# A change to a kernel

A Trainium2 kernel in raw Bass. Each change is traced through the code before it is run; then its result is given, and at the end why.

## The inputs

From the reference program:

~~~python
D_MODEL = 1024
BATCH = 1
SEQ = 1024
DEPTH = 1
DEC_BATCH = 1
DEC_SEQ = 64
PAST_LEN = 512
CHUNK = 64
D_MIX = D_MODEL
D_SSM = D_MIX // 2
D_CONV = D_MIX - D_SSM
SSM_GROUP = 16
N_SSM_GROUPS = D_SSM // SSM_GROUP
SSM_STATE = 64
CONV_WIDTH = 3
CONV_HEADS = 8
D_PROJ = D_SSM + 3 * D_CONV
N_EXPERTS = 64
TOP_K = 6
N_EXPERT_GROUPS = 8
TOPK_GROUPS = 4
D_EXPERT = 256
D_SHARED = D_EXPERT
ROUTED_SCALE = 2.5
MOE_BLOCK = 128
DEEPNORM_ALPHA = (2.0 * DEPTH) ** 0.25
DEEPNORM_BETA = (8.0 * DEPTH) ** -0.25
LN_EPS = 1e-5
RMS_EPS = 1e-6
kernel_name = 'hybrid_s5_shortconv_moe_stream'
~~~

The reference program's inputs, by name, type and shape:

~~~text
x_prompt: float32 [1, 1024, 1024]
x_sample: float32 [1, 64, 1024]
state_ssm_re: float32 [1, 1, 32, 64]
state_ssm_im: float32 [1, 1, 32, 64]
cache_conv: float32 [1, 1, 2, 512]
ln_in_g: float32 [1024]
ln_in_b: float32 [1024]
w_in: float32 [1, 1024, 2048]
lam_re: float32 [1, 32, 64]
lam_im: float32 [1, 32, 64]
log_dt: float32 [1, 32]
ssm_b_re: float32 [1, 32, 64, 16]
ssm_b_im: float32 [1, 32, 64, 16]
ssm_c_re: float32 [1, 32, 16, 64]
ssm_c_im: float32 [1, 32, 16, 64]
ssm_d: float32 [1, 512]
w_glu: float32 [1, 512, 512]
b_glu: float32 [1, 512]
conv_w: float32 [1, 3, 512]
beta_ssm: float32 [1, 512]
beta_conv: float32 [1, 512]
w_out: float32 [1, 1024, 1024]
ln1_g: float32 [1, 1024]
ln1_b: float32 [1, 1024]
w_router: float32 [1, 1024, 64]
router_bias: float32 [1, 64]
w_gate: float32 [1, 64, 1024, 256]
w_up: float32 [1, 64, 1024, 256]
w_down: float32 [1, 64, 256, 1024]
ws_gate: float32 [1, 1024, 256]
ws_up: float32 [1, 1024, 256]
ws_down: float32 [1, 256, 1024]
ln2_g: float32 [1, 1024]
ln2_b: float32 [1, 1024]
~~~

## The kernel

This version passes the check below. Parts that the changes do not touch are left out, as marked.

~~~python
from contextlib import ExitStack
import numpy as np
import concourse.bass as bass
from concourse import mybir
ALU = mybir.AluOpType
ACT = mybir.ActivationFunctionType
F32 = mybir.dt.float32
F32R = mybir.dt.float32r
I32 = mybir.dt.int32
BF16 = mybir.dt.bfloat16
P = 128
D = 1024
KD = D // P
# ... lines 14 to 16 left out
N_TILES = (N_TOK + P - 1) // P
# ... lines 18 to 21 left out
GROUPS = 32
GC = 16
STATE = 64
GT = P // GC
T = 8
NK = N_TOK // T
NKP = N_PROMPT // T
N_EXP = 64
N_EGRP = 8
TOP_GROUPS = 4
TOP_K = 6
# ... lines 33 to 36 left out
DN_SLOTS = 2
# ... lines 38 to 44 left out
ALPHA = 2.0 ** 0.25
# ... lines 46 to 57 left out
    def link(ins, sem=own):
        count[sem] = count.get(sem, 0) + 1
        ins.then_inc(sem, 1)
        eng.wait_ge(sem, count[sem])
# ... lines 62 to 70 left out
    def sb(self, name, shape, dt=F32, side=None):
        return self.ctx.enter_context(self.nc.sbuf_tensor(f"{self.stage}_{name}", shape, dt, side=side))
    def ps(self, name, shape, dt=F32):
        return self.ctx.enter_context(self.nc.psum_tensor(f"{self.stage}_{name}", shape, dt))
    def sem(self, name):
        self.sems.append(self.nc.alloc_semaphore(f"{self.stage}_{name}"))
        return self.sems[-1]
# ... lines 78 to 81 left out
def trunk_stage(nc, io, keep, co):
    with ExitStack() as ctx:
        m = Pools(nc, ctx, "trunk")
        x = m.sb("x", [P, N_TILES, D])
        lng, lnb = m.sb("lng", [P, D]), m.sb("lnb", [P, D])
# ... lines 87 to 95 left out
        par = m.sb("par", [P, 5, GROUPS])
# ... lines 97 to 148 left out
        def _(act):
# ... lines 150 to 166 left out
            def turned(i):
                for half in range(2):
# ... lines 169 to 171 left out
                    act.activation(keep.hT[:, 4 * half:4 * half + 4, i * P:i * P + w],
                                   pst[:, n % 4, :, 0:w], ACT.Copy).then_inc(s_ev, 1)
# ... lines 174 to 183 left out
            for k, dst in enumerate((co.cs, co.csw)):
                act.wait_ge(s_part, 2 + k)
                act.activation(dst[:, :], pso[:, 1 + k, :], ACT.Copy)
        @block.gpsimd
        def _(pool):
# ... lines 189 to 191 left out
            link(pool.affine_select(out=keep.ident[:, :], in_=ones_sq[:, :], compare_op=ALU.is_equal, fill=0.0,
                                    base=0, pattern=[[-1, P]], channel_multiplier=1))
# ... lines 194 to 197 left out
            link(pool.iota(fill_i[:, :], pattern=[[1, per_part]], base=ROWS, channel_multiplier=0))
# ... lines 199 to 210 left out
            link(pool.tensor_tensor(co.bbsw[:, :, :], tb_sw[:, 0], tb_sw[:, 1], ALU.subtract))
# ... lines 212 to 235 left out
        def _(v):
            link = chain(v, s_v)
            tt, ts, stt = v.tensor_tensor, v.tensor_scalar, v.scalar_tensor_tensor
            def cmul(outr, outi, ar, ai, br, bi, tmp):
# ... lines 240 to 243 left out
                tt(outr, tmp[0], tmp[1], ALU.subtract)
# ... lines 245 to 263 left out
            for k in range(2):
# ... lines 265 to 267 left out
                link(ts(n, n, ROUND, None, ALU.subtract))
# ... lines 269 to 330 left out
            link(tt(tmp[2], tmp[3], tmp[2], ALU.subtract))
# ... lines 332 to 352 left out
            link(tt(co.ah0[:, :], tmp[0], tmp[1], ALU.subtract))
# ... lines 354 to 356 left out
def mixing_stage(nc, io, keep, co):
    with ExitStack() as ctx:
        m = Pools(nc, ctx, "mix")
        RING = IN_RING
# ... lines 361 to 388 left out
        sb = m.ps("ssm", [P, 4, 512])
# ... lines 390 to 399 left out
        s_cvout, s_fin, s_finp, s_finc, s_out = m.sem("cvout"), m.sem("fin"), m.sem("finp"), m.sem("finc"), m.sem("out")
# ... lines 401 to 420 left out
        def _(sp):
# ... lines 422 to 468 left out
            for k, (re, im) in enumerate(((io.out_ssm_re_p, io.out_ssm_im_p), (io.out_ssm_re_s, io.out_ssm_im_s))):
                sp.dma_start(re[0, 0], fo[:, k, 0:STATE]).then_inc(s_out, 16)
                sp.dma_start(im[0, 0], fo[:, k, STATE:P]).then_inc(s_out, 16)
                n_out += 2
            sp.wait_ge(s_out, 16 * n_out)
# ... lines 474 to 476 left out
        def _(act):
            n = 0
            for kind, c in order:
                if kind in ("u", "v", "gb"):
                    for (lo, ln) in TOK_CHUNKS:
# ... lines 482 to 495 left out
                        act.activation(dst, src, ACT.Copy).then_inc(s_pact, 1)
                if kind == "T":
                    if c:
                        act.wait_ge(s_bu, 3 * c)
                    for h in range(2):
                        act.wait_ge(s_bpt, 2 * c + h + 1)
                        src = sb[:, h, :].rearrange("p (g q) -> p g q", g=4)
                        act.activation(bt[:, 4 * h:4 * h + 4, :], src, ACT.Copy).then_inc(s_bt, 1)
                        act.activation(btsw[:, 4 * h:4 * h + 4, 0:64], src[:, :, 64:128], ACT.Copy).then_inc(s_bt, 1)
                        act.activation(btsw[:, 4 * h:4 * h + 4, 64:128], src[:, :, 0:64], ACT.Copy).then_inc(s_bt, 1)
                if kind == "Y":
                    if c:
                        act.wait_ge(s_yout, 16 * T * c)
                    for j, (g0, gn) in enumerate(TRIPLES):
                        act.wait_ge(s_y, 3 * c + j + 1)
                        act.activation(y[:, g0:g0 + gn, :], sb[:, j, 0:gn * NK].rearrange("p (g k) -> p g k", g=gn),
                                       ACT.Copy).then_inc(s_yev, 1)
        @block.gpsimd
        def _(pool):
            link = chain(pool, s_g)
            def product(outr, outi, ar, ai, br, bi, t):
# ... lines 517 to 520 left out
                link(pool.tensor_tensor(outr, t[0], t[1], ALU.subtract))
# ... lines 522 to 547 left out
            link(pool.affine_select(out=swap[:, :], in_=swap[:, :], compare_op=ALU.not_equal, fill=-1.0,
                                    base=-64, pattern=[[-1, P]], channel_multiplier=1))
            link(pool.affine_select(out=swap[:, :], in_=swap[:, :], compare_op=ALU.not_equal, fill=1.0,
                                    base=64, pattern=[[-1, P]], channel_multiplier=1))
# ... lines 552 to 562 left out
            for c in range(KH):
# ... lines 564 to 570 left out
                for lvl in range(7):
# ... lines 572 to 576 left out
                    link(pool.tensor_tensor(cos[:, :, n:2 * n], a, b, ALU.subtract))
# ... lines 578 to 586 left out
        def _(pe):
            pn = 0
            for kind, c in order:
                if kind in column:
                    i = tiles.index((kind, c))
                    pe.wait_ge(s_w[i % RING], 16 * (i // RING + 1))
                    for lo, ln in TOK_CHUNKS:
                        if pn >= 3:
                            pe.wait_ge(*emptied[pn - 3])
                        for k in range(KD):
                            mm = pe.matmul(proj[:, pn % 3, 0:ln], win[:, i % RING, k, :], hT[:, k, lo:lo + ln],
                                           start=(k == 0), stop=(k == KD - 1))
                        mm.then_inc(s_proj, 1)
# ... lines 600 to 608 left out
                if kind == "S":
                    pe.wait_ge(s_c, c + 1)
                    for h in range(2):
                        for q in range(4):
                            gi = 4 * h + q
                            mm = pe.matmul(sb[0:GC, 2 + h, q * P:(q + 1) * P], co.bb[:, GT * c + gi, :],
                                           c1[:, gi, 0:T * GC], start=True, stop=True)
                    mm.then_inc(s_k, 1)
                    pe.wait_ge(s_bt, 6 * (c + 1))
                    pe.wait_ge(s_uin, 16 * T * (c + 1))
                    for j, (g0, gn) in enumerate(TRIPLES):
# ... lines 620 to 627 left out
                        for q in range(gn):
                            mm = pe.matmul(sb[:, b, q * NK:(q + 1) * NK], btsw[:, g0 + q, :], u[:, g0 + q, :],
                                           start=True, stop=True)
                        mm.then_inc(s_bu, 1)
                if kind == "Y":
                    pe.wait_ge(s_toep, 16 * T * (c + 1))
                    pe.wait_ge(s_rot, c + 1)
                    for j, (g0, gn) in enumerate(TRIPLES):
                        for q in range(gn):
# ... lines 637 to 639 left out
                            mm = pe.matmul(o, c2[:, gi, :], hs[:, gi, :], start=False, stop=True)
                        mm.then_inc(s_y, 1)
            pe.wait_ge(s_fin, KH)
            for k in range(2):
                pe.matmul(misc[0:GROUPS, k * P:(k + 1) * P], fin[:, k, 0, :], keep.ident[:, :], start=True, stop=False)
                mm = pe.matmul(misc[0:GROUPS, k * P:(k + 1) * P], fin[:, k, 1, :], swap[:, :], start=False, stop=True)
            mm.then_inc(s_finp, 1)
        @block.vector
        def _(v):
# ... lines 649 to 652 left out
            def coefficients(c):
# ... lines 654 to 662 left out
                link(tt(bp[:, :, :].rearrange("p g (s c) -> p g s c", c=GC), a, b, ALU.subtract), s_bp)
# ... lines 664 to 673 left out
                link(tt(c2[:, :, :].rearrange("p g (s c) -> p g s c", c=GC), a, b, ALU.subtract), s_c)
# ... lines 675 to 757 left out
def output_stage(nc, io, keep, rt):
    with ExitStack() as ctx:
# ... lines 760 to 762 left out
        w.dn_h, w.dn_l = m.sb("wd_h", [P, 2, D], F32R), m.sb("wd_l", [P, 2, D], F32R)
        w.eps = m.sb("eps", [P, 2])
        w.rr = m.sb("rr", [P, N_TILES, 2])
        with ExitStack() as early:
            a = Pools(nc, early, "out")
            w.out_h, w.out_l = (a.sb(n, [P, KD, D], F32R, "right") for n in ("wo_h", "wo_l"))
            gate_stage(nc, io, keep, w)
        rt.raw_up = rt.pool.sb("raw_up", [P, UP_SLOTS, 2, KD, D_EXP], F32, "right")
        rt.raw_dn = rt.pool.sb("raw_dn", [P, DN_SLOTS, 2, D], F32, "right")
        project_stage(nc, io, keep, w, rt)
def gate_stage(nc, io, keep, w):
    with ExitStack() as ctx:
# ... lines 775 to 783 left out
        raw = m.sb("raw", [P, 3, D])
# ... lines 785 to 802 left out
        def place(j):
            kind, k = PIECES[j]
            at = raw[:, j % 3, :]
            if kind == "out":
                return at, w.out_h[:, k, :], w.out_l[:, k, :]
            if kind == "dn":
                return at, w.dn_h[:, k, :], w.dn_l[:, k, :]
            pair = slice(2 * k, 2 * k + 2)
            return at.rearrange("p (k n) -> p k n", k=2), w.in_h[:, pair, :], w.in_l[:, pair, :]
# ... lines 812 to 814 left out
        def _(sp):
# ... lines 816 to 821 left out
            for j, (kind, k) in enumerate(PIECES):
# ... lines 823 to 827 left out
                at = place(j)[0]
# ... lines 829 to 835 left out
        def _(act):
# ... lines 837 to 850 left out
            def high(j):
                at, hi, _ = place(j)
                act.wait_ge(s_raw[j % 3], 16 * loads(j))
                scale = beta[:, j:j + 1] if PIECES[j][0] == "out" else 1.0
                act.activation(hi, at, ACT.Copy, scale=scale).then_inc(s_high, 1)
# ... lines 856 to 872 left out
        def _(pool):
# ... lines 874 to 886 left out
            for j in range(DVE_PIECES, len(PIECES)):
                at, hi, lo = place(j)
                pool.wait_ge(s_high, j + 1)
                pool.tensor_tensor(lo, at, hi.bitcast(F32), ALU.subtract).then_inc(s_low_pool, 1)
        @block.tensor
        def _(pe):
            def squares(part, tiles):
                for i in tiles:
                    mm = pe.matmul(pm[:, 2 * i + part:2 * i + part + 1], ssq[:, part, i * P:(i + 1) * P], ones[:, :],
                                   start=True, stop=True)
                return mm
# ... lines 898 to 900 left out
            for n, (ch, mo) in enumerate(glu):
# ... lines 902 to 904 left out
                for k in range(KH):
                    mm = pe.matmul(pl[:, n % 4, 0:ln], w_glu[:, k, mo * P:(mo + 1) * P],
                                   gn[:, k, lo:lo + ln], start=(k == 0), stop=(k == KH - 1))
                mm.then_inc(s_glu, 1)
# ... lines 909 to 917 left out
        def _(v):
# ... lines 919 to 930 left out
            def low(j):
                at, hi, lo = place(j)
                v.wait_ge(s_high, j + 1)
                if PIECES[j][0] == "out":
                    stt(out=lo, in0=at, scalar=beta[:, j:j + 1], in1=hi.bitcast(F32), op0=ALU.mult,
                        op1=ALU.subtract).then_inc(s_low_dve, 1)
                else:
                    tt(lo, at, hi.bitcast(F32), ALU.subtract).then_inc(s_low_dve, 1)
# ... lines 939 to 946 left out
                        low(j)
            add_square(len(glu) - 1)
            v.wait_ge(s_rt, 1)
            link(v.reciprocal(w.rr[:, :, :], w.rr[:, :, :]))
def project_stage(nc, io, keep, w, rt):
    with ExitStack() as ctx:
        m = Pools(nc, ctx, "proj")
        gT, ycT = keep.gT, keep.ycT
# ... lines 955 to 961 stand in the diff
        rs = m.sb("rs", [P, 2])
        hid_h, hid_l = m.sb("hid_h", [P, 2, P], F32R), m.sb("hid_l", [P, 2, P], F32R)
        NE, NG = N_EXP, N_EGRP
        sg, hid = res[:, 0:D_EXP], res[:, D_EXP:2 * D_EXP]
        lists = res[:, 512:512 + 2 * P].rearrange("p (s w) -> p s w", w=2)
        nblk, ends, cmp, one_e = (res[:, 768 + k * NE:768 + (k + 1) * NE] for k in range(4))
# ... lines 968 to 974 stand in the diff
        g8 = m.sb("g8", [P, NG, 8])
        gs, gl = m.sb("gs", [P, NG + TOP_GROUPS]), m.sb("gl", [P, NG + TOP_GROUPS])
        top_g, top_e, pen = m.sb("top_g", [P, 8]), m.sb("top_e", [P, 8]), m.sb("pen", [P, NG])
        wt, wsum = m.sb("wt", [P, N_TILES, NE]), m.sb("wsum", [P, 1])
        mask_b = m.sb("mask_b", [P, N_TILES, NE], BF16)
        upper, ones_b = m.sb("upper", [P, P], BF16), m.sb("ones_b", [P, P], BF16)
        first8, row = m.sb("first8", [P, 8]), m.sb("row", [P, TOP_K])
        pay = m.sb("pay", [P, N_TILES, TOP_K, 2])
        dst = m.sb("dst", [P, N_TILES, TOP_K], I32)
        eo, jo, over, before = (m.sb(n, [P, 1]) for n in ("eo", "jo", "over", "before"))
        whole, third, odd, both, in0, in1 = (m.sb(n, [P, 1]) for n in ("whole", "third", "odd", "both", "in0", "in1"))
        even_i, evens, trip = m.sb("even_i", [1, 64], I32), m.sb("evens", [1, 64]), m.sb("trip", [1, 1])
        at = m.sb("at", [P, 1], I32)
        po = m.ps("po", [P, 2, 2, 512])
        pt = m.ps("pt", [P, 2, 512])
# ... lines 990 to 997 stand in the diff
        s_up, s_silu, s_hid, s_ht, s_hh, s_hl, s_pd, s_out = (
            m.sem(n) for n in ("up", "silu", "hid", "ht", "hh", "hl", "pd", "out"))
        s_bias, s_const = m.sem("bias"), m.sem("const")
        s_mask, s_rank, s_key, s_dst, s_count, s_put = (
            m.sem(n) for n in ("mask", "rank", "key", "dst", "count", "put"))
# ... lines 1003 to 1025 stand in the diff
                for side, src in enumerate((io.w_gate, io.w_up)):
                    sp.dma_start(rt.raw_up[:, e, side, :, :],
                                 src[0, e].rearrange("(p k) n -> p k n", p=P)).then_inc(rt.up_in[e % 2], 16)
                if e < DN_SLOTS:
                    sp.dma_start(rt.raw_dn[:, e, :, :], io.w_down[0, e].rearrange("(p k) n -> p k n", p=P)).then_inc(
                        rt.down_in[e % 2], 16)
            sp.dma_start(res[:, :], io.resid[0:P, :]).then_inc(s_res, 16)
            sp.dma_start(lng[:, :], io.ln1_g[0].partition_broadcast(P)).then_inc(s_ln, 16)
            sp.dma_start(lnb[:, :], io.ln1_b[0].partition_broadcast(P)).then_inc(s_ln, 16)
            sp.dma_start(w_rt[:, :, :], io.w_router[0].rearrange("(k p) n -> p k n", p=P)).then_inc(s_wr, 16)
            sp.dma_start(bias, io.router_bias[0].partition_broadcast(P)).then_inc(s_bias, 16)
            for i in range(1, N_TILES):
                sp.wait_ge(s_z, 2 * i)
                sp.dma_start(res[:, :], io.resid[i * P:(i + 1) * P, :]).then_inc(s_res, 16)
                finished(i - 1)
# ... lines 1041 to 1056 stand in the diff
                if N_TILES + 2 > q >= 2:
                    act.wait_ge(s_po, 2 * (q - 1))
                elif q >= N_TILES + 2:
                    act.wait_ge(s_up, q - N_TILES - 1)
                if q >= N_TILES:
                    act.wait_ge(s_xt, 2 * (q - N_TILES + 1))
                n = rows_of(q)
                for part, src in enumerate((gT, ycT)):
                    act.activation(in_h[:, q % 2, KH * part:KH * (part + 1), 0:n], src[:, :, tile_of(q)],
                                   ACT.Copy).then_inc(s_inh, 1)
            def turned(i):
                for h, dst_t in enumerate((gT, ycT)):
                    act.wait_ge(s_tr, 2 * i + h + 1)
                    act.activation(dst_t[:, :, i * P:(i + 1) * P], pt[:, h, :].rearrange("p (k t) -> p k t", k=4),
                                   ACT.Copy).then_inc(s_xt, 1)
# ... lines 1072 to 1075 left out
                act.activation(x[:, i % 2, :], x[:, i % 2, :], ACT.Identity, bias=rs[:, 1:2],
                               scale=rs[:, 0:1]).then_inc(s_nm, 1)
            def gate(i):
                act.wait_ge(s_rl, i + 1)
                if i >= 2:
                    act.wait_ge(s_chosen, i - 1)
                act.activation(sc[:, i % 2, :], pm[:, 0:NE], ACT.Sigmoid).then_inc(s_lg, 1)
            def residual(i):
                act.wait_ge(s_res, 16 * (i + 1))
# ... lines 1085 to 1093 stand in the diff
                    act.wait_ge(s_hid, j)
                else:
                    act.wait_ge(s_z, 2 * N_TILES)
                act.activation(sg, po[:, 0, j % 2, 0:D_EXP], ACT.Silu).then_inc(s_silu, 1)
            def hid_high(j):
                act.wait_ge(s_ht, j + 1)
                if j:
                    act.wait_ge(s_pd, j)
                act.activation(hid_h[:, :, :], pm[:, 128:384].rearrange("p (k t) -> p k t", k=2),
# ... lines 1103 to 1110 stand in the diff
                if i >= 2:
                    turned(i - 2)
                if i:
                    normalise(i - 1)
                    residual(i)
                if i >= 2:
                    gate(i - 2)
                in_high(i + 1)
                if i:
# ... lines 1120 to 1143 left out
        def _(pool):
            link = chain(pool, s_pool)
            bound = pool.to_reg(SLOT_ROWS - 1)
            link(pool.memset(ones_b[:, :], 1.0))
            link(pool.affine_select(out=upper[:, :], in_=ones_b[:, :], compare_op=ALU.is_gt, fill=0.0, base=0,
                                    pattern=[[1, P]], channel_multiplier=-1))
            link(pool.iota(dst[:, 0, :], pattern=[[0, TOP_K]], base=0, channel_multiplier=1))
            link(pool.tensor_copy(row[:, :], dst[:, 0, :]))
            link(pool.memset(sel[:, NE:], BIG))
            link(pool.memset(gs[:, NG:], BIG))
            link(pool.memset(top_g[:, :], BIG))
            link(pool.memset(top_e[:, :], BIG))
            link(pool.iota(even_i[:, :], pattern=[[2, 64]], base=1, channel_multiplier=0))
            link(pool.tensor_scalar(evens[:, :], even_i[:, :], 0.5, None, ALU.add))
# ... lines 1158 to 1172 stand in the diff
                                    in_=io.slots.rearrange("(r s) w -> r (s w)", s=P),
                                    in_offset=bass.IndirectOffsetOnAxis(ap=at[:, 0:1], axis=0)).then_inc(s_lists, 16)
            pool.wait_ge(s_lists, 16)
        @block.tensor
        def _(pe):
            def split_product(out, a, b, free):
                (ah, al), (bh, bl) = a, b
                terms = [(s[:, k, :], t[:, k, free]) for k in range(ah.shape[1])
                         for s, t in ((ah, bh), (ah, bl), (al, bh))]
                for i, (s, t) in enumerate(terms):
                    mm = pe.matmul(out, s, t, start=(i == 0), stop=(i == len(terms) - 1))
                return mm
            def project(i, h):
# ... lines 1186 to 1189 left out
                for part in range(2):
                    ks = slice(KH * part, KH * (part + 1))
                    mm = split_product(po[:, n % 2, part, :], (in_h[:, i % 2, ks, :], in_l[:, i % 2, ks, :]),
                                       (w.out_h[:, ks, :], w.out_l[:, ks, :]), slice(512 * h, 512 * (h + 1)))
                mm.then_inc(s_po, 1)
# ... lines 1195 to 1202 left out
                    tr.then_inc(s_tr, 1)
            def route(i):
                pe.wait_ge(s_xt, 2 * i + 2)
                if i:
                    pe.wait_ge(s_lg, i)
                else:
                    pe.wait_ge(s_wr, 16)
                for k in range(KD):
                    src = (gT, ycT)[k // KH]
# ... lines 1212 to 1228 stand in the diff
                pe.wait_ge(s_xt, 2 * N_TILES)
                for j in range(N_TILES):
                    mm = pe.matmul(pt[:, 0, 0:NE], ones_b[:, :], mask_b[:, j, :], start=(j == 0),
                                   stop=(j == N_TILES - 1))
                mm.then_inc(s_count, 1)
            def up(j):
                q = N_TILES + j
                pe.wait_ge(s_inl, q + 1)
                if j < 2:
                    pe.wait_ge(s_z, 2 * LAST + 1)
                else:
                    pe.wait_ge(s_hid, j - 1)
                split_product(po[:, 0, j % 2, :], (in_h[:, q % 2, :, :], in_l[:, q % 2, :, :]), (w.in_h, w.in_l),
                              slice(0, 2 * D_EXP)).then_inc(s_up, 1)
# ... lines 1243 to 1251 left out
            def down(j):
                pe.wait_ge(s_hl, j + 1)
                if j:
                    pe.wait_ge(s_out, j)
                else:
                    pe.wait_ge(s_z, 2 * N_TILES)
                for h in range(2):
                    mm = split_product(po[:, 1, h, :], (hid_h, hid_l), (w.dn_h, w.dn_l), slice(512 * h, 512 * (h + 1)))
                mm.then_inc(s_pd, 1)
            def turn_tables():
                pe.wait_ge(s_eo, 1)
                for k, col in enumerate((in0, in1, third, odd)):
                    tr = pe.transpose(pt[0:1, 0, k * P:(k + 1) * P], col[:, 0:1], keep.ident[:, :])
                tr.then_inc(s_t, 1)
            def turn_lists():
                pe.wait_ge(s_lists, 16)
                for k in range(2):
                    tr = pe.transpose(pt[:, 1, k * P:(k + 1) * P], lists[:, :, k], keep.ident[:, :])
                tr.then_inc(s_turned, 1)
            for i in range(N_TILES):
# ... lines 1272 to 1301 stand in the diff
            tt, ts, stt = v.tensor_tensor, v.tensor_scalar, v.scalar_tensor_tensor
            def in_low(q):
                n = rows_of(q)
                for part, src in enumerate((gT, ycT)):
                    ks = slice(KH * part, KH * (part + 1))
                    v.wait_ge(s_inh, 2 * q + part + 1)
                    low = tt(in_l[:, q % 2, ks, 0:n], src[:, :, tile_of(q)], in_h[:, q % 2, ks, 0:n].bitcast(F32),
                             ALU.subtract)
                low.then_inc(s_inl, 1)
            def total(i, h):
                n = 2 * i + h
                cols = slice(512 * h, 512 * (h + 1))
                if h == 0:
                    v.wait_ge(s_alpha, i + 1)
                    if i >= 2:
                        v.wait_ge(s_tr, 2 * (i - 1))
                        v.wait_ge(s_tok[i % 2], 16 * (i // 2))
                        v.wait_ge(s_ax, i - 1)
                v.wait_ge(s_po, n + 1)
                z = x[:, i % 2, cols]
                link(stt(out=z, in0=po[:, n % 2, 0, :], scalar=w.rr[:, i, 0:1], in1=res[:, cols],
                         op0=ALU.mult, op1=ALU.add))
                link(stt(out=z, in0=po[:, n % 2, 1, :], scalar=w.rr[:, i, 1:2], in1=z, op0=ALU.mult, op1=ALU.add), s_z)
# ... lines 1325 to 1337 left out
            def choose_groups(i):
# ... lines 1339 to 1342 left out
                link(tt(sel[:, 0:NE], sc[:, i % 2, :], bias, ALU.add))
                per = NE // NG
# ... lines 1345 to 1352 left out
                sel3 = sel[:, 0:NE].rearrange("p (g e) -> p g e", g=NG)
                link(tt(sel3, sel3, bc(pen[:, :], 2, per), ALU.add))
            def choose_experts(i):
                link(v.max(first8[:, :], sel[:, 0:NE]))
                link(v.tensor_copy(top_e[:, 0:TOP_K], first8[:, 0:TOP_K]))
                link(v.match_replace(left[:, :], top_e[:, :], sel[:, :], TAKEN))
                link(ts(mask_b[:, i, :], left[:, 0:NE], TAKEN / 2, None, ALU.is_lt))
                if i == LAST:
                    link(v.memset(mask_b[LAST_ROWS:P, i, :], 0.0))
                v.sem_inc(s_mask, 1)
                own = wt[:, i, :]
                link(tt(own, sc[:, i % 2, :], mask_b[:, i, :], ALU.mult))
                link(v.reduce_sum(wsum[:, :], own, axis=mybir.AxisListType.X))
# ... lines 1366 to 1378 stand in the diff
                link(tt(eq, eq, bc(wt[:, i, :], 1, TOP_K), ALU.mult))
                link(v.reduce_sum(pay[:, i, :, 1], eq, axis=mybir.AxisListType.X))
                link(ts(pay[:, i, :, 0], row[:, :], float(i * P), None, ALU.add))
                link(ts(dst[:, i, :], first8[:, 0:TOP_K], -1.0, float(NO_SLOT), ALU.mult, ALU.add), s_dst)
            def hidden(j):
                v.wait_ge(s_silu, j + 1)
                if j:
                    v.wait_ge(s_ht, j)
                tt(hid, sg, po[:, 0, j % 2, D_EXP:], ALU.mult).then_inc(s_hid, 1)
            def hid_low(j):
                v.wait_ge(s_hh, j + 1)
                tt(hid_l[:, :, :], pm[:, 128:384].rearrange("p (k t) -> p k t", k=2), hid_h[:, :, :].bitcast(F32),
                   ALU.subtract).then_inc(s_hl, 1)
            def block_rows():
                link(v.memset(one_e, 1.0))
                v.wait_ge(s_count, 1)
                link(ts(nblk, pt[:, 0, 0:NE], 1.0 / P, 0.5 - 0.5 / P, ALU.mult, ALU.add))
                link(ts(nblk, nblk, ROUND, None, ALU.add))
                link(ts(nblk, nblk, ROUND, None, ALU.subtract))
# ... lines 1398 to 1403 left out
                link(tt(jo[:, :], row[:, 0:1], before[:, :], ALU.subtract))
                link(tt(over[:, :], row[:, 0:1], ends[:, NE - 1:NE], ALU.is_ge))
                link(ts(eo[:, :], eo[:, :], float(NE - 1), None, ALU.min))
# ... lines 1407 to 1410 left out
            def block_counts():
                for slot, n in ((third, UP_SLOTS), (odd, 2)):
                    link(ts(whole[:, :], eo[:, :], 1.0 / n, 0.5 / n - 0.5, ALU.mult, ALU.add))
                    link(ts(whole[:, :], whole[:, :], ROUND, None, ALU.add))
                    link(ts(whole[:, :], whole[:, :], ROUND, None, ALU.subtract))
# ... lines 1416 to 1419 left out
                link(tt(evens[:, :], evens[:, :], ends[0:1, NE - 1:NE].to_broadcast([1, 64]), ALU.is_lt))
                link(v.reduce_sum(trip[:, :], evens[:, :], axis=mybir.AxisListType.X))
                link(ts(trip[:, :], trip[:, :], 2.0, -float(BEFORE), ALU.mult, ALU.add))
            def write_tables():
                v.tensor_copy(rt.tab[0:1, 4, 0:NE], ends[0:1, :])
                v.tensor_copy(rt.tab[0:1, 4, NE:NE + 1], trip[:, :])
                v.wait_ge(s_t, 1)
                v.tensor_copy(rt.tab[0:1, 0:4, :], pt[0:1, 0, :].rearrange("p (k n) -> p k n", k=4))
            in_low(0)
            for i in range(N_TILES):
                if i:
                    total(i - 1, 1)
                if i >= 3:
                    choose_experts(i - 3)
                if i:
                    norm(i - 1)
                    gain(i - 1)
                total(i, 0)
# ... lines 1438 to 1443 stand in the diff
            in_low(LAST + 2)
# ... lines 1445 to 1487 stand in the diff
        raw_up, raw_dn = rt.raw_up, rt.raw_dn
        up_h, up_l = m.sb("up_h", [P, 2, 2, KD, D_EXP], F32R), m.sb("up_l", [P, 2, 2, KD, D_EXP], F32R)
        idx_g, idx_s = m.sb("idx_g", [P, 2], I32), m.sb("idx_s", [P, 2], I32)
        xg = m.sb("xg", [P, 2, D])
        x_h, x_l = m.sb("x_h", [P, 2, KD, P], F32R), m.sb("x_l", [P, 2, KD, P], F32R)
        sg = m.sb("sg", [P, 2, D_EXP])
        hid = m.sb("hid", [P, 2, D_EXP])
        dn_h, dn_l = m.sb("dn_h", [P, 2, 2, D], F32R), m.sb("dn_l", [P, 2, 2, D], F32R)
        hid_h, hid_l = m.sb("hid_h", [P, 2, 2, P], F32R), m.sb("hid_l", [P, 2, 2, P], F32R)
        y = m.sb("y", [P, 2, D])
# ... lines 1498 to 1516 left out
        def wait(eng, sem, value):
            if not isinstance(value, int) or value > 0:
                eng.wait_ge(sem, value)
        def known(n, first):
            return not isinstance(n, int) or n >= first
# ... lines 1522 to 1533 left out
        def at(n):
            return slice(n, n + 1) if isinstance(n, int) else bass.ds(n, 1)
# ... lines 1536 to 1541 left out
        def _(sp):
# ... lines 1543 to 1558 left out
            AHEAD = UP_SLOTS + DN_SLOTS
            LOOP = UP_SLOTS * DN_SLOTS
# ... lines 1561 to 1570 left out
            for e in range(N_EXP - UP_SLOTS, N_EXP):
                down(e, e % 2, ends(e - DN_SLOTS))
        @block.scalar
        def _(act):
            def up_high(n, par, slot, half):
                act.activation(up_h[:, par, half, :, :],
                               raw_up[:, bass.ds(slot, 1), half, :, :].rearrange("p a k n -> p (a k) n"),
                               ACT.Copy).then_inc(up_h_done, 1)
# ... lines 1579 to 1592 left out
            def y_out(n, par):
                wait(act, down_done, n + 1)
                wait(act, added[par], dma_count(n - 2, par) if not isinstance(n, int) else 16 * (n // 2))
                act.activation(y[:, par, :].rearrange("p (h n) -> p h n", h=2), p_dn[:, :, :], ACT.Copy).then_inc(y_act, 1)
            def x_high(n, par):
                wait(act, x_turned, n + 1)
                wait(act, up_done, n - 1)
                for h in range(2):
                    act.activation(x_h[:, par, 4 * h:4 * h + 4, :], p_tr[:, h, :].rearrange("p (k t) -> p k t", k=4),
                                   ACT.Copy).then_inc(xh_done, 1)
            def hid_high(n, par):
                wait(act, hid_turned, n + 1)
                wait(act, down_done, n - 1)
                act.activation(hid_h[:, par, :, :], p_ht[:, 0:2 * P].rearrange("p (k t) -> p k t", k=2),
                               ACT.Copy).then_inc(hidh_done, 1)
            def down_high(n, par):
                in0, in1 = arrivals(act, n)
                slot = entry(act, ODD, n, DN_SLOTS - 1)
# ... lines 1611 to 1615 left out
                act.activation(dn_h[:, par, :, :], raw_dn[:, bass.ds(slot, 1), :, :].rearrange("p a k n -> p (a k) n"),
                               ACT.Copy).then_inc(dn_h_done, 1)
            def body(n, par, more):
                if isinstance(n, int) and n == 0:
# ... lines 1620 to 1640 left out
        def _(pool):
# ... lines 1642 to 1650 left out
            def scatter(n, par):
# ... lines 1652 to 1655 left out
                pool.indirect_dma_start(out=io.acc[par], in_=y[:, par, :], in_offset=None,
# ... lines 1657 to 1659 left out
            def body(n, par, more):
                if isinstance(n, int) and n == 0:
# ... lines 1662 to 1676 left out
        def _(pe):
            def up(n, par):
                wait(pe, xl_done, n + 1)
                wait(pe, up_l_done, n + 1)
                wait(pe, hid_done, n - 1)
                terms = [(x[:, par, k, :], w[:, par, :, k, :]) for k in range(KD)
                         for x, w in ((x_h, up_h), (x_h, up_l), (x_l, up_h))]
                for i, (x, w) in enumerate(terms):
                    mm = pe.matmul(p_gu[:, par, :].rearrange("p (a n) -> p a n", a=2), x, w, start=(i == 0), stop=(i == len(terms) - 1))
                mm.then_inc(up_done, 1)
            def down(n, par):
# ... lines 1688 to 1690 left out
                for h in range(2):
# ... lines 1692 to 1694 left out
                    for i, (a, w) in enumerate(terms):
                        mm = pe.matmul(p_dn[:, h, :], a, w, start=(i == 0), stop=(i == len(terms) - 1))
                mm.then_inc(down_done, 1)
            def turn_x(n, par):
                wait(pe, gathered[par], dma_count(n, par))
                wait(pe, xl_done, n)
                for k in range(KD):
                    tr = pe.transpose(p_tr[:, k // 4, (k % 4) * P:(k % 4 + 1) * P], xg[:, par, k:D:KD],
                                      keep.ident[:, :])
                tr.then_inc(x_turned, 1)
            def turn_hid(n, par):
                wait(pe, hid_done, n + 1)
                wait(pe, hidl_done, n)
                for k in range(2):
                    tr = pe.transpose(p_ht[:, k * P:(k + 1) * P], hid[:, par, k:D_EXP:2], keep.ident[:, :])
                tr.then_inc(hid_turned, 1)
# ... lines 1711 to 1718 stand in the diff
                    turn_x(n + 2, par)
                if known(n, 2):
                    down(n - 2, par)
            second, last = over_blocks(pe, body)
            turn_hid(last, 0)
            down(second, 1)
            down(last, 0)
        @block.vector
        def _(v):
            tt, stt = v.tensor_tensor, v.scalar_tensor_tensor
            def hidden(n, par):
                wait(v, silu_done, n + 1)
                wait(v, hid_turned, n - 1)
                stt(out=hid[:, par, :], in0=sg[:, par, :], scalar=rt.wgt[:, at(n)], in1=p_gu[:, par, D_EXP:],
                    op0=ALU.mult, op1=ALU.mult).then_inc(hid_done, 1)
            def up_low(n, par, halves=(0, 1)):
                slot = entry(v, THIRD, n, UP_SLOTS - 1)
                for half in halves:
                    wait(v, up_h_done, n * 2 + (half + 1))
                    low = tt(up_l[:, par, half, :, :],
                             raw_up[:, bass.ds(slot, 1), half, :, :].rearrange("p a k n -> p (a k) n"),
                             up_h[:, par, half, :, :].bitcast(F32), ALU.subtract)
                if 1 in halves:
                    low.then_inc(up_l_done, 1)
            def x_low(n, par):
                for h in range(2):
                    wait(v, xh_done, n * 2 + (h + 1))
                    low = tt(x_l[:, par, 4 * h:4 * h + 4, :], p_tr[:, h, :].rearrange("p (k t) -> p k t", k=4),
                             x_h[:, par, 4 * h:4 * h + 4, :].bitcast(F32), ALU.subtract)
                low.then_inc(xl_done, 1)
            def hid_low(n, par):
                wait(v, hidh_done, n + 1)
                tt(hid_l[:, par, :, :], p_ht[:, 0:2 * P].rearrange("p (k t) -> p k t", k=2),
                   hid_h[:, par, :, :].bitcast(F32), ALU.subtract).then_inc(hidl_done, 1)
            def down_low(n, par):
                slot = entry(v, ODD, n, DN_SLOTS - 1)
                wait(v, dn_h_done, n + 1)
                tt(dn_l[:, par, :, :], raw_dn[:, bass.ds(slot, 1), :, :].rearrange("p a k n -> p (a k) n"),
                   dn_h[:, par, :, :].bitcast(F32), ALU.subtract).then_inc(dn_l_done, 1)
            def body(n, par, more):
                if isinstance(n, int) and n == 0:
# ... lines 1760 to 1762 left out
                hidden(n, par)
                if known(n, 1):
                    hid_low(n - 1, 1 - par)
# ... lines 1766 to 1774 left out
            hid_low(last, 0)
            down_low(last, 0)
def final_stage(nc, io, keep):
    with ExitStack() as ctx:
        m = Pools(nc, ctx, "final")
        x, x2 = m.sb("x", [P, N_TILES, D]), m.sb("x2", [P, N_TILES, D])
        lng, lnb = m.sb("lng", [P, D]), m.sb("lnb", [P, D])
# ... lines 1782 to 1785 left out
        s_lng, s_lnb, s_eps, s_sum, s_mean, s_square, s_neg, s_std, s_y, s_out, s_v = (
# ... lines 1787 to 1789 left out
        def _(sp):
            for i in range(N_TILES):
                for half, dst in enumerate((x, x2)):
                    sp.dma_start(dst[:, i, :], io.acc[half][i * P:(i + 1) * P, :]).then_inc(s_x[i], 16)
# ... lines 1794 to 1797 left out
            for i in range(N_TILES):
                sp.wait_ge(s_y, i + 1)
                if i < N_TILES - 1:
                    sp.dma_start(io.out_y_p[0, i * P:(i + 1) * P, :], x[:, i, :]).then_inc(s_out, 16)
                else:
                    sp.dma_start(io.out_y_s[0], x[0:LAST_ROWS, i, :]).then_inc(s_out, 16)
            sp.wait_ge(s_out, 16 * N_TILES)
# ... lines 1805 to 1808 left out
        def _(act):
            act.wait_ge(s_eps, 1)
            act.activation(warm[:, :], eps[:, :], ACT.Sqrt)
            for i in range(N_TILES):
# ... lines 1813 to 1815 left out
                act.activation(neg[:, i:i + 1], sums[:, i:i + 1], ACT.Copy, scale=-1.0 / D).then_inc(s_neg, 1)
# ... lines 1817 to 1820 left out
                act.activation(rs[:, i:i + 1], squares[:, i:i + 1], ACT.Sqrt, bias=eps[:, 0:1],
                               scale=1.0 / D).then_inc(s_std, 1)
# ... lines 1823 to 1842 left out
def build(nc, args):
    io = Names()
    io.x_prompt, io.x_sample, io.state_ssm_re = args["x_prompt"], args["x_sample"], args["state_ssm_re"]
    io.state_ssm_im, io.cache_conv, io.ln_in_g = args["state_ssm_im"], args["cache_conv"], args["ln_in_g"]
    io.ln_in_b, io.w_in, io.lam_re = args["ln_in_b"], args["w_in"], args["lam_re"]
    io.lam_im, io.log_dt, io.ssm_b_re = args["lam_im"], args["log_dt"], args["ssm_b_re"]
    io.ssm_b_im, io.ssm_c_re, io.ssm_c_im = args["ssm_b_im"], args["ssm_c_re"], args["ssm_c_im"]
    io.ssm_d, io.w_glu, io.b_glu = args["ssm_d"], args["w_glu"], args["b_glu"]
    io.conv_w, io.beta_ssm, io.beta_conv = args["conv_w"], args["beta_ssm"], args["beta_conv"]
    io.w_out, io.ln1_g, io.ln1_b = args["w_out"], args["ln1_g"], args["ln1_b"]
    io.w_router, io.router_bias, io.w_gate = args["w_router"], args["router_bias"], args["w_gate"]
    io.w_up, io.w_down, io.ws_gate = args["w_up"], args["w_down"], args["ws_gate"]
    io.ws_up, io.ws_down, io.ln2_g = args["ws_up"], args["ws_down"], args["ln2_g"]
    io.ln2_b, io.out_y_p, io.out_y_s = args["ln2_b"], args["out_y_p"], args["out_y_s"]
    io.out_ssm_re_p, io.out_ssm_im_p, io.out_conv_p = args["out_ssm_re_p"], args["out_ssm_im_p"], args["out_conv_p"]
    io.out_ssm_re_s, io.out_ssm_im_s, io.out_conv_s = args["out_ssm_re_s"], args["out_ssm_im_s"], args["out_conv_s"]
    def dram(name, shape):
        return nc.dram_tensor(name, shape, F32, kind="Internal").ap()
    io.resid = dram("resid", (ROWS, D))
    io.ud = dram("ud", (D_HALF, N_TOK))
    io.yd = dram("yd", (D_HALF, N_TOK))
    io.slots = dram("slots", (SLOT_ROWS, 2))
    io.tok = dram("tok", (ROWS, D))
    io.acc = [dram("acc0", (ROWS, D)), dram("acc1", (ROWS, D))]
# ... lines 1867 to 1935 left out
~~~

## The check

Each version is built for the chip and then run in the instruction-level simulator with its race detector on. The run must end, and the outputs must be finite and agree with the reference within bounds. A version can fail by a data race, a semaphore race, a deadlock, NaN or inf, wrong values, a read of memory that it has not written, or a refusal by the build. The simulator fills memory that was never written with NaN and refuses most reads of bytes that still belong to an earlier tile.

## Change 1, to the kernel above

~~~diff
--- before.py
+++ after.py
@@ -955,7 +955,7 @@
         lng, lnb = m.sb("lng", [P, D]), m.sb("lnb", [P, D])
         in_h, in_l = m.sb("in_h", [P, 2, KD, P], F32R), m.sb("in_l", [P, 2, KD, P], F32R)
         res = m.sb("res", [P, D])
-        x, ax = m.sb("x", [P, 2, D]), m.sb("ax", [P, D])
+        x, ax = m.sb("x", [P, 2, D]), m.sb("ax", [P, 2, D])
         w_rt = m.sb("w_rt", [P, KD, N_EXP])
         stats = m.sb("stats", [P, 2, 6])
         mv = m.sb("mv", [P, 2])
@@ -968,7 +968,7 @@
         spare = keep.small[:, :]
         eq = spare[:, 0:TOP_K * NE].rearrange("p (k e) -> p k e", k=TOP_K)
         sc = spare[:, TOP_K * NE:(TOP_K + 2) * NE].rearrange("p (a e) -> p a e", a=2)
-        keys = spare[:, (TOP_K + 2) * NE:(TOP_K + 4) * NE].rearrange("p (a e) -> p a e", a=2)
+        key = spare[:, (TOP_K + 2) * NE:(TOP_K + 3) * NE]
         bias, base = spare[:, (TOP_K + 4) * NE:(TOP_K + 5) * NE], m.sb("base", [P, NE])
         base_i = spare[:, 0:NE].bitcast(I32)
         sel, left = m.sb("sel", [P, NE + 2]), m.sb("left", [P, NE + 2])
@@ -990,8 +990,8 @@
         pg = m.ps("pg", [P, 512])
         pm = m.ps("pm", [P, 512])
         s_ln, s_v, s_pool = m.sem("ln"), m.sem("vch"), m.sem("poolch")
-        s_res, s_alpha, s_ax, s_acc = (m.sem(n) for n in ("res", "alpha", "ax", "acc"))
-        s_tok = [m.sem("tok0"), m.sem("tok1")]
+        s_res, s_alpha, s_ax = (m.sem(n) for n in ("res", "alpha", "ax"))
+        s_tok, s_acc = [m.sem("tok0"), m.sem("tok1")], [m.sem("acc0"), m.sem("acc1")]
         s_inh, s_inl, s_po, s_z, s_zd, s_std, s_rstd, s_nm, s_gain, s_x = (
             m.sem(n) for n in ("inh", "inl", "po", "z", "zd", "std", "rstd", "nm", "gain", "x"))
         s_tr, s_xt, s_wr, s_rl, s_lg, s_chosen = (m.sem(n) for n in ("tr", "xt", "wr", "rl", "lg", "chosen"))
@@ -1003,23 +1003,21 @@
         s_at, s_eo, s_t, s_lists, s_turned = (m.sem(n) for n in ("at", "eo", "t", "lists", "turned"))
         block = ctx.enter_context(nc.Block())
         LAST = N_TILES - 1
-        PAIRS = (N_TILES + 1) // 2
         def rows_of(q):
             return LAST_ROWS if q == LAST else P
         def tile_of(q):
             return slice(q % N_TILES * P, q % N_TILES * P + rows_of(q))
-        def pair(n):
-            return range(2 * n, min(2 * n + 2, N_TILES))
         @block.sync
         def _(sp):
             def store(j):
                 sp.wait_ge(s_out, j + 1)
-                sp.dma_start(io.acc[0][j * P:(j + 1) * P, :], ax[:, :]).then_inc(s_acc, 16)
+                q = N_TILES + j
+                sp.dma_start(io.acc[0][j * P:(j + 1) * P, :], ax[:, q % 2, :]).then_inc(s_acc[q % 2], 16)
             def finished(i):
                 sp.wait_ge(s_x, i + 1)
                 sp.dma_start(io.tok[i * P:(i + 1) * P, :], x[:, i % 2, :]).then_inc(s_tok[i % 2], 16)
                 sp.wait_ge(s_ax, i + 1)
-                sp.dma_start(io.acc[1][i * P:(i + 1) * P, :], ax[:, :]).then_inc(s_acc, 16)
+                sp.dma_start(io.acc[1][i * P:(i + 1) * P, :], ax[:, i % 2, :]).then_inc(s_acc[i % 2], 16)
             def prefetch(e):
                 if e >= 2:
                     sp.wait_ge(rt.up_in[e % 2], 32 * (e // 2) + 32 * (e % 2))
@@ -1041,16 +1039,18 @@
             sp.sem_inc(rt.up_in[1], 32)
             sp.sem_inc(rt.down_in[1], 16)
             sp.wait_ge(s_po, 2 * N_TILES)
-            for e in range(DN_SLOTS):
-                prefetch(e)
+            prefetch(0)
             finished(LAST)
-            for j in range(N_TILES):
+            store(0)
+            prefetch(1)
+            for j in range(1, N_TILES):
                 store(j)
-                if j == 1:
-                    prefetch(DN_SLOTS)
+                if j == 3:
+                    prefetch(2)
             for k in range(2):
                 sp.wait_ge(s_tok[k], 16 * len(range(k, N_TILES, 2)))
-            sp.wait_ge(s_acc, 16 * 2 * N_TILES)
+            for k in range(2):
+                sp.wait_ge(s_acc[k], 16 * N_TILES)
         @block.scalar
         def _(act):
             def in_high(q):
@@ -1085,9 +1085,9 @@
                 act.mul(res[:, :], res[:, :], ALPHA).then_inc(s_alpha, 1)
             def scaled(i):
                 act.wait_ge(s_x, i + 1)
-                if i:
-                    act.wait_ge(s_acc, 16 * i)
-                act.mul(ax[:, :], x[:, i % 2, :], ALPHA).then_inc(s_ax, 1)
+                if i >= 2:
+                    act.wait_ge(s_acc[i % 2], 16 * (i // 2))
+                act.mul(ax[:, i % 2, :], x[:, i % 2, :], ALPHA).then_inc(s_ax, 1)
             def silu(j):
                 act.wait_ge(s_up, j + 1)
                 if j:
@@ -1103,8 +1103,9 @@
                                ACT.Copy).then_inc(s_hh, 1)
             def shared(j):
                 act.wait_ge(s_pd, j + 1)
-                act.wait_ge(s_acc, 16 * (N_TILES + j))
-                act.activation(ax[:, :].rearrange("p (h n) -> p h n", h=2), po[:, 1, :, :], ACT.Copy).then_inc(s_out, 1)
+                q = N_TILES + j
+                act.wait_ge(s_acc[q % 2], 16 * (q // 2))
+                act.activation(ax[:, q % 2, :].rearrange("p (h n) -> p h n", h=2), po[:, 1, :, :], ACT.Copy).then_inc(s_out, 1)
             in_high(0)
             residual(0)
             for i in range(N_TILES):
@@ -1158,15 +1159,21 @@
             link(pool.iota(base_i, pattern=[[-P * SLOT_SETS, NE]], base=NO_SLOT, channel_multiplier=0))
             pool.tensor_copy(base[:, :], base_i).then_inc(s_const, 1)
             pool.wait_ge(s_ln, 32)
-            for i in range(N_TILES):
+            def offset(i):
                 pool.wait_ge(s_gain, i + 1)
                 pool.tensor_tensor(x[:, i % 2, :], x[:, i % 2, :], lnb[:, :], ALU.add).then_inc(s_x, 1)
-            for i in range(N_TILES):
+            def put(i):
                 pool.wait_ge(s_dst, i + 1)
                 for k in range(TOP_K):
                     pool.indirect_dma_start(out=io.slots, in_=pay[:, i, k, :], in_offset=None,
                                             out_offset=bass.IndirectOffsetOnAxis(ap=dst[:, i, k:k + 1], axis=0),
                                             bounds_check=bound, oob_is_err=False).then_inc(s_put, 16)
+            for i in range(N_TILES):
+                offset(i)
+                if i >= 3:
+                    put(i - 3)
+            for i in range(N_TILES - 3, N_TILES):
+                put(i)
             pool.wait_ge(s_at, 1)
             pool.wait_ge(s_put, 16 * TOP_K * N_TILES)
             pool.indirect_dma_start(out=lists.rearrange("p s w -> p (s w)"), out_offset=None,
@@ -1212,17 +1219,15 @@
                     mm = pe.matmul(pm[:, 0:NE], src[:, k % KH, i * P:(i + 1) * P], w_rt[:, k, :], start=(k == 0),
                                    stop=(k == KD - 1))
                 mm.then_inc(s_rl, 1)
-            def rank(n):
-                if n == 0:
+            def rank(i):
+                if i == 0:
                     pe.wait_ge(s_const, 1)
                 else:
-                    pe.wait_ge(s_key, n)
-                for i in pair(n):
-                    pe.wait_ge(s_mask, i + 1)
-                    out = pg[:, i % 2 * NE:(i % 2 + 1) * NE]
-                    mm = pe.matmul(out, upper[:, :], mask_b[:, i, :], start=True, stop=(i == 0))
-                    for j in range(i):
-                        mm = pe.matmul(out, ones_b[:, :], mask_b[:, j, :], start=False, stop=(j == i - 1))
+                    pe.wait_ge(s_key, i)
+                pe.wait_ge(s_mask, i + 1)
+                mm = pe.matmul(pg[:, 0:NE], upper[:, :], mask_b[:, i, :], start=True, stop=(i == 0))
+                for j in range(i):
+                    mm = pe.matmul(pg[:, 0:NE], ones_b[:, :], mask_b[:, j, :], start=False, stop=(j == i - 1))
                 mm.then_inc(s_rank, 1)
             def count():
                 pe.wait_ge(s_mask, N_TILES)
@@ -1272,30 +1277,34 @@
                 project(i, 0)
                 if i >= 2:
                     route(i - 2)
+                if i >= 4:
+                    rank(i - 4)
                 project(i, 1)
                 if i:
                     turn_x(i - 1)
             up(0)
-            rank(0)
+            rank(LAST - 3)
             route(LAST - 1)
             turn_hid(0)
             up(1)
+            rank(LAST - 2)
             turn_x(LAST)
             down(0)
             route(LAST)
             turn_hid(1)
             for j in range(2, N_TILES):
                 up(j)
+                if j == 2:
+                    rank(LAST - 1)
                 if j == 4:
                     count()
-                if 1 <= j - 2 < PAIRS:
-                    rank(j - 2)
+                    rank(LAST)
                 if j == LAST:
                     turn_tables()
+                    turn_lists()
                 down(j - 1)
                 turn_hid(j)
             down(LAST)
-            turn_lists()
         @block.vector
         def _(v):
             link = chain(v, s_v)
@@ -1366,13 +1375,9 @@
                 link(ts(wsum[:, :], wsum[:, :], 1e-30, None, ALU.max))
                 link(v.reciprocal(wsum[:, :], wsum[:, :]))
                 link(ts(own, own, wsum[:, 0:1], ROUTED_SCALE, ALU.mult, ALU.mult), s_chosen)
-            def take_ranks(n):
-                v.wait_ge(s_rank, n + 1)
-                for i in pair(n):
-                    took = tt(keys[:, i % 2, :], base[:, :], pg[:, i % 2 * NE:(i % 2 + 1) * NE], ALU.subtract)
-                link(took, s_key)
             def place(i):
-                key = keys[:, i % 2, :]
+                v.wait_ge(s_rank, i + 1)
+                link(tt(key, base[:, :], pg[:, 0:NE], ALU.subtract), s_key)
                 link(tt(key, key, mask_b[:, i, :], ALU.mult))
                 link(v.max(first8[:, :], key))
                 link(tt(eq, bc(key, 1, TOP_K), bc(first8[:, 0:TOP_K], 2, NE), ALU.is_equal))
@@ -1438,6 +1443,8 @@
                 in_low(i + 1)
                 if i >= 2:
                     choose_groups(i - 2)
+                if i >= 4:
+                    place(i - 4)
             total(LAST, 1)
             choose_experts(LAST - 2)
             norm(LAST)
@@ -1445,43 +1452,43 @@
             gain(LAST)
             hidden(0)
             hid_low(0)
-            take_ranks(0)
             choose_groups(LAST - 1)
             in_low(LAST + 3)
             choose_experts(LAST - 1)
             hidden(1)
             hid_low(1)
             in_low(LAST + 4)
-            place(0)
+            place(LAST - 3)
             choose_groups(LAST)
             hidden(2)
             hid_low(2)
             in_low(LAST + 5)
             choose_experts(LAST)
-            place(1)
+            place(LAST - 2)
             hidden(3)
-            for n in (1, 2, 3):
-                j = n + 2
-                hid_low(j)
-                in_low(LAST + 3 + j)
-                take_ranks(n)
-                for i in pair(n):
-                    place(i)
-                hidden(j + 1)
-            hid_low(LAST - 2)
-            in_low(LAST + 1 + LAST)
-            take_ranks(PAIRS - 1)
+            hid_low(3)
+            in_low(LAST + 6)
+            place(LAST - 1)
+            hidden(4)
+            hid_low(4)
+            in_low(LAST + 7)
             place(LAST)
+            hidden(5)
+            hid_low(5)
+            in_low(LAST + 8)
             block_rows()
-            hidden(LAST - 1)
-            hid_low(LAST - 1)
+            hidden(6)
+            hid_low(6)
+            in_low(LAST + 9)
             block_counts()
+            hidden(7)
+            hid_low(7)
             write_tables()
-            hidden(LAST)
-            hid_low(LAST)
             v.wait_ge(s_turned, 1)
             v.tensor_copy(rt.idx, pt[:, 1, 0:P])
             v.tensor_copy(rt.wgt, pt[:, 1, P:2 * P])
+            hidden(LAST)
+            hid_low(LAST)
 def expert_stage(nc, io, keep, rt):
     with ExitStack() as ctx:
         m = Pools(nc, ctx, "moe")
@@ -1711,8 +1718,9 @@
             def body(n, par, more):
                 if isinstance(n, int) and n == 0:
                     turn_x(0, 0)
+                up(n, par)
+                if isinstance(n, int) and n == 0:
                     turn_x(1, 1)
-                up(n, par)
                 if known(n, 1):
                     turn_hid(n - 1, 1 - par)
                 if more:
~~~

### Trace

1. The diff in order.
 - `ax` grows from [P, D] to [P, 2, D], which is 4 KiB more per partition.
 - `keys` (two halves) becomes `key`, in the same bytes of `keep.small`.
 - `s_acc` becomes a pair.
 - `PAIRS` and `pair` go.
 - `store`, `finished`, `scaled` and `shared` index `ax` and `s_acc` by parity.
 - SP moves `prefetch(1)` after `store(0)` and `prefetch(2)` to j == 3.
 - Pool interleaves `offset(i)` and `put(i - 3)`.
 - PE's `rank` becomes one tile per call, in `pg[:, 0:NE]`, and its calls move; `turn_lists` moves before `down(7)`.
 - Vector loses `take_ranks`, `place` takes its own rank, and the tail is reordered.
 - In the expert stage `turn_x(1, 1)` moves behind `up(0, 0)`.

2. `ax` slots. With 1088 tokens, N_TILES is 9 and LAST is 8. `scaled(i)` waits `s_acc[i % 2]` for `16 * (i // 2)`: i = 2 waits 16 (tile 0), i = 7 waits 48 (tiles 1, 3, 5), i = 8 waits 64. `shared(0)` has q = 9: parity 1, wait 64, and the odd tiles 1, 3, 5, 7 give 4 × 16. `shared(1)` has q = 10: wait 80, from the five even tiles. q = 17 waits 128. There are 18 stores, 9 per parity, so the final `16 * N_TILES` is exact. Only one store is in flight per semaphore, since the next write of that slot waits for the full count. The DMA page's rule of one semaphore per in-flight slot is kept.

3. SP. `prefetch(0)` still follows `sp.wait_ge(s_po, 2 * N_TILES)`, which matters because `raw_up` is allocated on the right after `w.out_h` and `w.out_l` are released. `prefetch(2)` waits `up_in[0] >= 32`, which the two loads of `prefetch(0)` give. `finished(LAST)` still precedes `store(0)`. No wait here is circular by itself.

4. Space. `ax` adds 4096 bytes. The sizes of `keep.small`, `rt.tab` and others stand in unprinted lines, so the total cannot be formed.

5. Pool. Can `put(i - 3)` hold back an `offset` that its own `place` needs? At i = 3, `put(0)` waits `s_dst >= 1`, given by `place(0)` in Vector trip 4. That trip needs `total(4, 0)`, hence `s_ax >= 3`, hence `s_x >= 3` (`offset(2)`), and `choose_groups(2)`, hence `route(2)`, hence `s_xt >= 6`, hence `offset(2)` again. `offset(4)` is not needed until later. At i = 7, `put(4)` needs `place(4)` in trip 8, which needs `offset(6)`. No cycle.

6. Ranks inside the main loop. PE at trip 4 runs `project(4, 0)`, `route(2)`, `rank(0)`. `rank(0)` waits `s_const >= 1` and `s_mask >= 1`, and `choose_experts(0)` ran in Vector trip 3. Vector trip 4 ends with `place(0)`, which waits `s_rank >= 1` and raises `s_key` to 1. PE trip 5 has `rank(1)` waiting `s_key >= 1`. In trip 8, `rank(4)` waits `s_key >= 4` (`place(3)`, Vector trip 7) and `s_mask >= 5` (`choose_experts(4)`, trip 7). Vector trip 8 ends with `place(4)`. After the loop `s_key` is 5. The single `pg` region is safe, because each `rank` waits until the previous one was read.

7. PE's straight-line tail against Vector's. PE runs, in queue order:
 `up(0)`, `rank(LAST - 3)` = `rank(5)`, `route(7)`, `turn_hid(0)`, `up(1)`, `rank(LAST - 2)` = `rank(6)`, `turn_x(8)`, `down(0)`, `route(8)`, `turn_hid(1)`.
 Vector runs: `total(8, 1)`, `choose_experts(6)`, `norm(8)`, `in_low(10)`, `gain(8)`, `hidden(0)`, `hid_low(0)`, `choose_groups(7)`, `in_low(11)`, `choose_experts(7)`, `hidden(1)`, `hid_low(1)`, `in_low(12)`, `place(LAST - 3)` = `place(5)`.
 `rank(5)` waits `s_key >= 5` and `s_mask >= 6`: `place(4)` and `choose_experts(5)`, both in trip 8, so it passes. `turn_hid(0)` needs `hidden(0)`, which needs `silu(0)` after `up(0)`, so it passes too.

8. Who meets `rank(6)`? Its `pe.wait_ge(s_key, i)` asks for 6. Each `place` raises `s_key` once, by `link(tt(key, base[:, :], pg[:, 0:NE], ALU.subtract), s_key)`. Places 0 to 4 give 5, so the sixth increment comes only from `place(5)`. In Vector's order `place(5)` stands behind `hid_low(1)`.
 `hid_low(1)` begins with `v.wait_ge(s_hh, j + 1)`, that is 2. `s_hh` rises in `hid_high(1)`, after `act.wait_ge(s_ht, j + 1)`, again 2. `s_ht` counts `turn_hid` calls: the body is unprinted, but `hid_high(j)` wanting j + 1 and `hidden(j)` wanting j fix one per call. The second, `turn_hid(1)`, is on PE behind `rank(6)`.

9. Test of the cycle. PE stands at `rank(6)`, waiting for Vector's `place(5)`. Vector stands at `hid_low(1)`, waiting for ACT's `hid_high(1)`. ACT waits for PE's `turn_hid(1)`, which stands behind the wait in `rank(6)`. Could PE go round the wait? The TensorE page allows only a weight load to be pulled ahead of matmuls in flight, and an explicit wait holds what follows it in that program. Could Vector reach `place(5)` early? Its waits stand in program order too. Before the diff the tail had `rank(0)` at the earlier place, needing only `s_const` and two masks, and no rank between `up(1)` and `turn_hid(1)`, so this edge is new.

10. The cycle does not hang on N_TILES: the loop places up to LAST - 4, giving `s_key` = LAST - 3, and `rank(LAST - 2)` needs one more. Nor does it depend on timing. Everything before it can run: `up(1)` needs `s_inl >= 11`, met by `in_low(10)`, and `hidden(1)` needs only `silu(1)`.

11. Remaining places, briefly. `turn_lists` writes `pt` bank 1 while `write_tables` reads bank 0, and `turn_tables` waits `s_eo`, so no bank is shared at once. In the expert stage `up(0, 0)` reads what `x_low(0)` made from `turn_x(0, 0)`, and `turn_x(1, 1)` keeps its wait `xl_done >= 1`; its neighbours close without a new circle in the printed lines.

12. Weighing. The cycle PE `rank(6)`, Vector `hid_low(1)`, ACT `hid_high(1)`, PE `turn_hid(1)` holds on every schedule. The space total is open but gives no shown fault, and no race or wrong value was found before that point. The forecast is that the run stops in the projection stage with engines waiting on each other.

Verdict before the run: it deadlocks (chance of passing: 4 in 100).

### Result

The version deadlocked.

~~~text
DeadlockException: Deadlock detected!
simulate(): machine quiescent with 18 timeline(s) still parked — deadlock:
  core 0 I-3195: parked on SemWait { wait: SyncWait { sync_type: semaphore, id: 137, ant_name: Some("proj_out"), wait_mode: sem_ge_imm, wait_value: Some(1), wait_reg: None }, receive_overhead_ns: 0 }
  core 0 I-3403: parked on SemWait { wait: SyncWait { sync_type: semaphore, id: 124, ant_name: Some("proj_tr"), wait_mode: sem_ge_imm, wait_value: Some(17), wait_reg: None }, receive_overhead_ns: 8 }
  core 0 I-3587: parked on SemWait { wait: SyncWait { sync_type: semaphore, id: 143, ant_name: Some("proj_dst"), wait_mode: sem_ge_imm, wait_value: Some(6), wait_reg: None }, receive_overhead_ns: 8 }
  core 0 I-4344: parked on SemWait { wait: SyncWait { sync_type: semaphore, id: 142, ant_name: Some("proj_key"), wait_mode: sem_ge_imm, wait_value: Some(6), wait_reg: None }, receive_overhead_ns: 12 }
  core 0 I-5481: parked on SemWait { wait: SyncWait { sync_type: semaphore, id: 134, ant_name: Some("proj_hh"), wait_mode: sem_ge_imm, wait_value: Some(2), wait_reg: None }, receive_overhead_ns: 7 }
[cut]
~~~

## Trying a fix

Steps 8 and 9 found it: `proj_key` 6 is `rank(6)`, `proj_hh` 2 is `hid_low(1)`, and ACT's `proj_tr` 17 wants `turn_x(8)`, also behind `rank(6)`. `rank(7)` before `turn_hid(2)` repeats the slip, since `place(6)` follows `hid_low(2)`. Both ranks must move later.

~~~diff
--- before.py
+++ after.py
@@ -1288,5 +1288,4 @@
             turn_hid(0)
             up(1)
-            rank(LAST - 2)
             turn_x(LAST)
             down(0)
@@ -1295,6 +1294,6 @@
             for j in range(2, N_TILES):
                 up(j)
-                if j == 2:
-                    rank(LAST - 1)
+                if j in (2, 3):
+                    rank(LAST - 4 + j)
                 if j == 4:
                     count()
~~~

`rank(6)` now follows `turn_hid(1)` and `rank(7)` follows `turn_hid(2)`, so `place(5)` and `place(6)` can raise `s_key` to 6 and 7. `rank(8)` already follows `turn_hid(3)`, behind which `place(7)` stands. Every rank still precedes, on PE, the step its own `place` blocks. No count or byte changes. The remaining risk is a fault hidden so far in the table tail or in the expert stage's moved `turn_x(1, 1)`, whose neighbours are partly unprinted. Chance of passing: 84 in 100.

The patched version passed the check.

The run confirms that both cycles are gone (the patched version was not run on a chip). It is a cure and keeps the change's one-tile ranks; two of them are issued later. "Both ranks must move later" is too strong: `place(LAST - 3)` before `hid_low(1)` and `place(LAST - 2)` before `hid_low(2)` would break the same cycles. That other order was not run, and ACT's order there is left out. No run tested the move of `rank(7)` alone.

## Why change 1 failed

A wait on PE holds all that follows it in PE's program, so its producer may not depend on anything queued there behind it. The rule comes from the code's fixed orders. Before the change, the first rank in the tail needed no `s_key`, and `take_ranks(0)` stood before `hid_low(1)`. A chip would hang too: the Trainium skill's page "Debugging Trainium Hangs" names an unsatisfiable set of semaphore waits as a cause.

The trace in hindsight. The forecast before the first run was right, and step 8 decided it. Step 9 is false where it says "ACT waits for PE's `turn_hid(1)`": the message stops ACT at `turned(8)`, which needs `turn_x(LAST)`, also behind `rank(6)`, so the cycle still closes. That part rested on ACT's left-out order. Step 10 is false where it says that `hidden(1)` needs only `silu(1)`: by `v.wait_ge(s_ht, j)` it also waits for `turn_hid(0)`, which stands ahead of `rank(6)`, so it still passes. The trace missed the second cycle, at `rank(LAST - 1)`. The space doubt of step 4 is settled: the version built and ran, and the patched version passed with the same tiles.

To carry over. When a wait is added to or moved within one engine's fixed order, find the increment that meets its exact count, and check that no step its producer must pass first depends on work queued behind that wait.
